# A change to a kernel

A Trainium2 kernel in raw Bass. Each change is traced through the code before it is run; then its result is given, and at the end why.

## The inputs

From the reference program:

~~~python
D_MODEL = 2048
BATCH = 1
SEQ = 256
DEPTH = 1
ATTN_HEADS = 8
ATTN_HEAD_DIM = 128
ATTN_WIDTH = ATTN_HEADS * ATTN_HEAD_DIM
DILATED_PATTERNS = ((128, 1), (512, 4), (2048, 16))
Q_BLOCK = 128
ROPE_THETA = 500000.0
ROT_DIM = ATTN_HEAD_DIM // 4
HGRN_HEADS = 8
HGRN_EXPAND = 128
HGRN_HEAD_V = 128
HGRN_KEY_WIDTH = HGRN_HEADS * HGRN_EXPAND
HGRN_VAL_WIDTH = HGRN_HEADS * HGRN_HEAD_V
HGRN_CHUNK = 64
MIX_WIDTH = ATTN_WIDTH + HGRN_VAL_WIDTH
IN_WIDTH = 3 * ATTN_WIDTH + 2 * HGRN_KEY_WIDTH + 2 * HGRN_VAL_WIDTH
D_FF = 5632
CONV_WIDTH = 3
N_MOD = 6
EPS = 1e-6
kernel_name = "hybrid_dilated_swa_hgrn2_convffn_adaln"
_drawn_inputs = setup_inputs
def setup_inputs(seed: int = 0) -> dict:
    key = jax.random.key(seed)
    ks = jax.random.split(key, 16)
    f32 = jnp.float32
    nrm = lambda k, shape, s: jax.random.normal(k, shape, f32) * s
    x = jax.random.normal(ks[0], (BATCH, SEQ, D_MODEL), f32)
    c = jax.random.normal(ks[1], (BATCH, D_MODEL), f32)
    offset = jax.random.randint(ks[2], (BATCH, 1), 0, 1024, dtype=jnp.int32)
    positions = offset + jnp.arange(SEQ, dtype=jnp.int32)[None, :]
    return {
        "x": x,
        "c": c,
        "positions": positions,
        "w_ada": nrm(ks[3], (DEPTH, D_MODEL, N_MOD * D_MODEL), 0.5 * D_MODEL ** -0.5),
        "b_ada": nrm(ks[4], (DEPTH, N_MOD * D_MODEL), 0.01),
        "norm1_w": 1.0 + nrm(ks[5], (DEPTH, D_MODEL), 0.02),
        "w_in": nrm(ks[6], (DEPTH, D_MODEL, IN_WIDTH), D_MODEL ** -0.5),
        "lb_logits": nrm(ks[7], (DEPTH + 1, HGRN_KEY_WIDTH), 0.5),
        "gnorm_w": 1.0 + nrm(ks[8], (DEPTH, HGRN_HEAD_V), 0.02),
        "w_out": nrm(ks[9], (DEPTH, MIX_WIDTH, D_MODEL), MIX_WIDTH ** -0.5),
        "norm2_w": 1.0 + nrm(ks[10], (DEPTH, D_MODEL), 0.02),
        "w_up": nrm(ks[11], (DEPTH, D_MODEL, 2 * D_FF), D_MODEL ** -0.5),
        "conv_w": nrm(ks[12], (DEPTH, CONV_WIDTH, 2 * D_FF), CONV_WIDTH ** -0.5),
        "conv_b": nrm(ks[13], (DEPTH, 2 * D_FF), 0.01),
        "w_down": nrm(ks[14], (DEPTH, D_FF, D_MODEL), D_FF ** -0.5),
        "final_norm_w": 1.0 + nrm(ks[15], (D_MODEL,), 0.02),
    }
def setup_inputs(seed=0):
    import zlib
    import numpy as np
    out = dict(_drawn_inputs(seed))
    spreads = {}
    factors = {'b_ada': 5.189,
     'norm1_w': 8.0,
     'lb_logits': 7.013,
     'gnorm_w': 8.0,
     'norm2_w': 8.0,
     'conv_b': 39.506,
     'final_norm_w': 7.547}
    for name, (base, spread) in spreads.items():
        noise = np.random.default_rng([zlib.crc32(name.encode()), seed]).standard_normal(out[name].shape)
        drawn = base * np.exp(spread * noise) if base else spread * noise
        out[name] = __import__('jax').numpy.asarray(drawn.astype(out[name].dtype))
    for name, factor in factors.items():
        out[name] = (out[name] * factor).astype(out[name].dtype)
    return out
~~~

## The kernel

This version passes the check below. Parts that the changes do not touch are left out, as marked.

~~~python
from contextlib import ExitStack
import numpy as np
import concourse.bass as bass
from concourse import mybir
F32 = mybir.dt.float32
F32R = mybir.dt.float32r
U8 = mybir.dt.uint8
I32 = mybir.dt.int32
ALU = mybir.AluOpType
ACT = mybir.ActivationFunctionType
AX = mybir.AxisListType
P = 128
SEQ, D, FF = 256, 2048, 5632
KT = D // P
TB = SEQ // P
HEADS, DH = 8, 128
ROT = DH // 4
LEVELS = 8
NF = FF // P
EPS = 1e-6
SCALE = DH ** -0.5
UW = 512
UK = 2
RING = 4
AHEAD = RING
AW = D // 2
HQ, HF, HG, AQ, AK = 0, 8, 16, 24, 32
SH1, SC1, G1, SH2, SC2, G2 = range(6)
GROUPS = (("hq", 0), ("hf", 0), ("hi", 0), ("hq", 1), ("hf", 1), ("hi", 1), ("aq", 0), ("ak", 0), ("av", 0),
          ("aq", 1), ("ak", 1), ("av", 1), ("hg", 0), ("hg", 1))
COLUMN = {"aq": 0, "ak": 1024, "av": 2048, "hq": 3072, "hf": 4096, "hi": 5120, "hg": 6144}
SLOT = {"aq": AQ, "ak": AK, "hq": HQ, "hf": HF}
NG = len(GROUPS)
GROUP = {key: n for n, key in enumerate(GROUPS)}
PROJ_UNITS = NG * 8
OUT0, UP0 = PROJ_UNITS, PROJ_UNITS + 32
HGRN_AT = [8 * (3 + hd) for hd in range(HEADS)]
ATT_AT = (72, 81, 90, 91, 98, 99, 106, 107)
# ... lines 39 to 65 stand in the diff
        self.tiles = 4 if kind == "channel" else 2
        self.unit0, self.tile0, self.pe0, self.ada0, self.chan0 = last
        self.pe_per = units - 1 + self.tiles
# ... lines 69 to 74 left out
        self.kind, self.units, self.tiles, self.pe_per, self.ada = ph.kind, ph.units, ph.tiles, ph.pe_per, ph.ada
        self.unit0, self.tile0 = ph.unit0 + n * ph.units, ph.tile0 + n * ph.tiles
# ... lines 77 to 84 left out
        self.eng, self.sem, self.n, self.base = eng, sem, 0, 0
    def do(self, ins):
        ins.then_inc(self.sem, 1)
        self.n += 1
    def wait(self, but=0):
        self.eng.wait_ge(self.sem, self.base + self.n - but)
    def then(self, ins):
        self.do(ins)
        self.wait()
# ... lines 94 to 98 left out
def constants():
    t, s = np.arange(P)[:, None], np.arange(P)[None, :]
# ... lines 101 to 111 stand in the diff
def build(nc, x, c, positions, w_ada, b_ada, norm1_w, w_in, lb_logits, gnorm_w, w_out,
          norm2_w, w_up, conv_w, conv_b, w_down, final_norm_w, tab_f32, tab_lv, out):
# ... lines 114 to 117 left out
    with ExitStack() as ctx:
        def at(off, name, shape, dt=F32):
            return nc.alloc_sbuf_tensor_at(name, [P] + shape, dt, offset=BASE + off)
        def sem(name):
            return ctx.enter_context(nc.semaphore(name))
        BASE = 16512
        K = 1024
        wraw = at(0, "wraw", [RING, UK, UW])
        araw = at(16 * K, "araw", [RING, AW])
        whi = at(32 * K, "whi", [RING, UK, UW], F32R)
        wlo = at(48 * K, "wlo", [RING, UK, UW], F32R)
# ... lines 129 to 133 left out
        Z = 96 * K
# ... lines 135 to 140 left out
        lvl = at(Z + 67 * K, "lvl", [LEVELS, P])
# ... lines 142 to 160 stand in the diff
        mlo_h = at(Z, "mlo_h", [HEADS, SEQ], F32R)
        mhi_a = at(Z + 24 * K, "mhi_a", [HEADS, SEQ], F32R)
        mlo_a = at(Z + 32 * K, "mlo_a", [HEADS, SEQ], F32R)
# ... lines 164 to 173 left out
        Q = Z + 104 * K
        ident = at(Q, "ident", [P])
        ones = at(Q + 512, "ones", [P])
        evt = at(Z + 111 * K + 864 - 4 * K, "evt", [4, SEQ])
        NPRM = 65 + 4 * 88
# ... lines 179 to 185 stand in the diff
        csilu = small[:, 0:16]
# ... lines 187 to 191 left out
        den = [small[:, 126:128], small[:, 134:136]]
        rden = [small[:, 128:130], small[:, 136:138]]
        epsc = small[:, 130:131]
        epsq = small[:, 131:132]
        oss, ord_ = small[:, 138:154], small[:, 154:170]
        bank = ctx.enter_context(nc.psum_tensor("bank", [P, 8, 512], F32))
        ps = [bank[:, b, :] for b in range(8)]
        col2 = [ps[7][:, 400 + 8 * hh:408 + 8 * hh] for hh in range(3)] + [ps[6][:, 400:408]]
        s_in = sem("s_in")
        s_inc = sem("s_inc")
        s_cst = sem("s_cst")
        s_lvm = sem("s_lvm")
        s_x = sem("s_x")
        s_xre = sem("s_xre")
        s_w = [sem(f"s_w{j}") for j in range(RING)]
        s_as = [sem(f"s_as{j}") for j in range(RING)]
# ... lines 208 to 214 stand in the diff
        s_evt = sem("s_evt")
# ... lines 216 to 222 left out
        s_colr = sem("s_colr")
        s_g1 = sem("s_g1")
        s_v = sem("s_v")
# ... lines 226 to 240 left out
        s_h = sem("s_h")
# ... lines 242 to 249 stand in the diff
        s_scB = sem("s_scB")
        s_mA = sem("s_mA")
        s_mB = sem("s_mB")
        s_cross = sem("s_cross")
        s_crossC = sem("s_crossC")
        s_o = sem("s_o")
        s_oc = sem("s_oc")
# ... lines 257 to 261 left out
        s_S = sem("s_S")
# ... lines 263 to 268 stand in the diff
        s_amh = sem("s_amh")
        s_amix = sem("s_amix")
# ... lines 271 to 275 left out
        s_xr = sem("s_xr")
# ... lines 277 to 286 stand in the diff
            with sp.Fori(0, KT // 2) as r:
                for n, (mod, row) in enumerate(((SH1, 0), (SC1, 0), (SH1, 1), (SC1, 1))):
                    sp.wait_ge(s_ada, r * 4 + (n + 1))
# ... lines 290 to 296 stand in the diff
                row = p % 16 * P
                sp.wait_ge(s_ada, 2 * KT + p + 1)
                sp.dma_start(araw[:, p % RING],
                             w_ada[row:row + P, mod * D + half * AW:mod * D + (half + 1) * AW]).then_inc(s_a[p % RING], 16)
            p = 0
            for v in range(UP0):
# ... lines 303 to 305 left out
                if v < PROJ_UNITS:
                    name, g = GROUPS[v // 8]
                    col = COLUMN[name] + g * UW
                    load(v, w_in[v % 8 * UK * P:(v % 8 + 1) * UK * P, col:col + UW])
                else:
# ... lines 311 to 317 stand in the diff
                sp.wait_ge(s_ada, number + 1)
                src = w_ada[bass.ds(row, P), mod * D + half * AW:mod * D + (half + 1) * AW]
                sp.dma_start(araw[:, slot], src).then_inc(s_a[slot], 16)
            ph = UP
            def pairs(first, last, ada):
                with sp.Fori(first, last) as i:
                    for half in range(2):
                        for j in range(8):
                            load_unit(w_up, i * 16 + (ph.unit0 + half * 8 + j), j % RING, j * UK * P, i * UW + half * FF)
                            if ada and j % 4 == 1:
                                n = half * 2 + j // 4
                                load_ada(i * 4 + (ph.ada0 + n), n, G2, i * (2 * P) + n // 2 * P, n % 2)
# ... lines 330 to 344 left out
        def _(gp):
# ... lines 346 to 358 left out
            for t in range(3):
                gp.dma_start(rows[0:88, 1 + t, :], conv_w[0, t].rearrange("(r p) -> r p", p=P)).then_inc(s_in, 16)
# ... lines 361 to 390 stand in the diff
                    init_half(1)
                for hh in range(2, 6):
                    if s == SUM_AT[hh - 2] + 2:
# ... lines 394 to 401 stand in the diff
                if s == SUM_AT[5] + 3:
                    gp.wait_ge(s_col, 6)
                    init_acc(acc_g2[:], G2, s_accg)
            gp.wait_ge(s_h, 2 * KT)
# ... lines 406 to 411 left out
        def _(act):
# ... lines 413 to 443 left out
            for k in range(KT // 2):
                act.wait_ge(s_xT, k + 1)
# ... lines 446 to 453 stand in the diff
                    act.activation(h[:, k, 0, :], htmp[:, k % 2], ACT.Copy).then_inc(s_hhi, 1)
                    if n == 0 and k % 2 and k // 2 < AHEAD:
# ... lines 456 to 458 left out
            def evacuate(n):
                name, g = GROUPS[n]
                act.wait_ge(s_pe, 8 * n + 8)
                for q in range(2):
                    src = ps[n % 2 * 2 + q]
                    if name in ("hi", "av"):
                        col = (name == "av") * HEADS * DH + g * UW
                        act.activation(vtok[:, q, col:col + UW], src, ACT.Copy).then_inc(s_ev, 1)
                    elif name == "hg":
                        act.activation(gtok[:, q, g * UW:(g + 1) * UW], src, ACT.Silu).then_inc(s_ev, 1)
                    else:
# ... lines 470 to 493 stand in the diff
                        act.wait_ge(s_ev, ev(GROUP["hf", hd // 4]))
                        if hd:
# ... lines 496 to 509 stand in the diff
                        for b in range(TB):
                            st.do(act.activation(osq[:, b], ps[6][:, b * P:(b + 1) * P], ACT.Square,
                                                 accum_out=oss[:, 2 * hd + b:2 * hd + b + 1]))
# ... lines 513 to 517 left out
                for a in range(HEADS):
                    buf, s0 = ATT_BUF[a], ATT_AT[a]
                    before = [e for e in range(a) if ATT_BUF[e] == buf]
                    if s == s0 + 2:
                        act.wait_ge(s_smax, a + 1)
# ... lines 523 to 531 stand in the diff
                            act.wait_ge(s_ao, before[-1] + 1)
                        act.activation(probT[buf][:], ps[ATT_S[a]][:, 0:3 * P], ACT.Copy).then_inc(s_pTc, 1)
# ... lines 534 to 592 left out
        def _(pe):
# ... lines 594 to 640 left out
            def token_unit(n, j, hi, lo, tiles):
                slot = j % RING
                for b in range(TB):
                    out, tok = ps[n % 2 * 2 + b], slice(b * P, (b + 1) * P)
                    for k in range(UK):
                        kk = tiles + k
                        first, end = j == 0 and k == 0, j == 7 and k == UK - 1
                        pe.matmul(out, hi(kk, tok), whi[:, slot, k, :], start=first, stop=False)
                        pe.matmul(out, hi(kk, tok), wlo[:, slot, k, :], start=False, stop=False)
# ... lines 650 to 685 stand in the diff
                    for b in range(TB):
                        col = (4 * half + hd) * DH
                        last = pe.transpose(ps[banks[hd // 2]][:, hd % 2 * SEQ + b * P:hd % 2 * SEQ + (b + 1) * P],
                                            gtok[:, b, col:col + DH], ident[:])
                    if hd % 2:
                        last.then_inc(s_yT, 1)
            def attn_scores(a):
# ... lines 693 to 703 stand in the diff
                    pe.wait_ge(s_pTc, a - 1)
# ... lines 705 to 711 left out
            def attn_out(a):
                cols = slice((HEADS + a) * DH, (HEADS + a + 1) * DH)
                out, pT = ps[ATT_O[a]], probT[ATT_BUF[a]]
                pe.wait_ge(s_ev, ev(GROUP["av", a // 4]))
                pe.wait_ge(s_pTc, a + 1)
                if a == 3:
                    pe.wait_ge(s_oc, HEADS)
                    pe.wait_ge(s_colr, 4)
                elif a > 3:
                    pe.wait_ge(s_amix, a - 1)
                pe.matmul(out[:, 0:SEQ], vtok[:, 0, cols], pT[:, 0:SEQ], start=True, stop=False, skip_group_check=True)
                pe.matmul(out[:, P:SEQ], vtok[:, 1, cols], pT[:, SEQ:], start=False, stop=True,
                          skip_group_check=True).then_inc(s_ao, 1)
            def column_sums(hh):
                pe.wait_ge(s_ada, 2 * KT + 16 * (hh + 1) + 4)
                if hh == 3:
                    pe.wait_ge(s_oc, HEADS)
                for k in range(8):
                    col = hh % 2 * AW + k * P
                    last = pe.matmul(col2[hh][:, k:k + 1], acc[:, col:col + P], ones[:, 0:1], start=True, stop=True)
                last.then_inc(s_col, 1)
# ... lines 733 to 742 left out
            def after(s):
# ... lines 744 to 765 left out
                elif s == 114:
                    pe.wait_ge(s_pTc, HEADS)
                    hgrn_transposes(1, (5, 7))
            for n in range(NG):
                for j in range(8):
# ... lines 771 to 777 stand in the diff
                        token_unit(n, j, lambda kk, tok: h[:, kk, 0, tok], lambda kk, tok: h[:, kk, 1, tok], j * UK)
# ... lines 779 to 787 left out
            for g in range(4):
                for j in range(8):
                    u = OUT0 + 8 * g + j
                    if j == 0:
                        if g == 0:
                            pe.wait_ge(s_hmix, 2)
                        elif g == 1:
# ... lines 795 to 801 stand in the diff
                            pe.wait_ge(s_amix, 2 * pair + 2)
# ... lines 803 to 805 left out
                    after(u)
# ... lines 807 to 813 stand in the diff
                        if j == 0:
                            pe.wait_ge(s_evac, i * 4 + (ph.tile0 + f - reuse + 1 + 4))
                        cols = slice(f * P, (f + 1) * P)
# ... lines 817 to 824 left out
                    if j < ph.units - 1:
                        last.then_inc(s_pe, 1)
                    if between:
                        between(j)
# ... lines 829 to 835 stand in the diff
                            pe.wait_ge(s_evac, i * 2 + (ph.tile0 + b - reuse + 1 + 4))
                        for k in range(UK):
                            kk = j * UK + k
                            first, end = kk == 0, kk == ph.units * UK - 1
# ... lines 840 to 869 left out
        def _(dve):
# ... lines 871 to 893 left out
            def first_sums(r0, r1):
                with dve.Fori(r0, r1) as r:
                    for n in range(4):
# ... lines 897 to 899 left out
                        dve.scalar_tensor_tensor(out=a[:], in0=astart[:, n], scalar=csilu[:, bass.ds(r * 2 + n // 2, 1)],
# ... lines 901 to 914 stand in the diff
                st.then(dve.scalar_tensor_tensor(out=ang, in0=turns, scalar=-part, in1=ang, op0=ALU.mult, op1=ALU.add))
            PI = float(np.float32(3.1415925))
# ... lines 917 to 953 left out
            def lo_part(unit, slot, ready):
                dve.wait_ge(s_hi, unit)
                dve.wait_ge(s_pe, ready)
                dve.tensor_tensor(wlo[:, slot], wraw[:, slot], whi[:, slot].bitcast(F32), ALU.subtract).then_inc(s_lo, 1)
# ... lines 958 to 966 left out
            def second_norm(hh):
                dve.wait_ge(s_col, hh + 1)
                cols = slice(hh % 2 * 8, hh % 2 * 8 + 8)
                if hh < 2:
                    dve.tensor_copy(B2[:, cols], col2[hh]).then_inc(s_colr, 1)
# ... lines 972 to 992 stand in the diff
                    st.wait()
                elif l == LEVELS - 2:
                    ins.then_inc(s_lvB, 1)
# ... lines 996 to 1042 stand in the diff
                                  ALU.subtract).then_inc(s_amix, 1)
            def hgrn_gated(half):
                dve.wait_ge(s_ev, ev(GROUP["hg", half]))
# ... lines 1046 to 1058 left out
            def out_columns(g):
                dve.wait_ge(s_xre, 16)
                dve.wait_ge(s_g1, 2 if g < 2 else 4)
                dve.wait_ge(s_pe, OUT0 + 8 * g + 8)
                for b in range(TB):
                    cols = slice(g * UW, (g + 1) * UW)
                    st.wait()
                    dve.tensor_tensor(ytmp[:], ps[g % 2 * 2 + b], g1b[:, cols], ALU.mult).then_inc(s_evac, 1)
                    dve.wait_ge(s_evac, 2 * g + b + 1 + 4)
                    st.do(dve.tensor_tensor(x1[:, b, cols], x1[:, b, cols], ytmp[:], ALU.add))
            dve.wait_ge(s_lvm, 1)
# ... lines 1070 to 1077 stand in the diff
                for hd in range(HEADS):
                    if s == HGRN_AT[hd]:
                        first_level(hd)
                    elif s in (HGRN_AT[hd] + 1, HGRN_AT[hd] + 2, HGRN_AT[hd] + 3):
                        l = 2 * (s - HGRN_AT[hd])
                        level(hd, l - 1)
# ... lines 1084 to 1089 stand in the diff
                    st.then(dve.reciprocal(ord_, ord_))
                for a in range(HEADS):
# ... lines 1092 to 1105 left out
                for hh in range(4):
                    if s == SUM_AT[hh] + 2:
                        second_norm(hh)
# ... lines 1109 to 1116 stand in the diff
            h_tiles(1, lambda k: ps[4 + (k // 2) % 4][:, (k % 2) * SEQ:(k % 2 + 1) * SEQ], A2, B2,
                    lambda k: KT // 2 + k // 2 + 1)
# ... lines 1119 to 1229 left out
def kernel(**inputs):
# ... lines 1231 to 1236 left out
    f32, lv = constants()
    for name, a in [(n, _np.ascontiguousarray(inputs[n])) for n in _INS] + [("tab_f32", f32), ("tab_lv", lv)]:
        arrays[f"in_{name}"] = a
        args.append(nc.dram_tensor(f"in_{name}", a.shape, _mybir.dt.from_np(a.dtype), kind="ExternalInput").ap())
    args.append(nc.dram_tensor("out_0", (1, SEQ, D), _mybir.dt.float32, kind="ExternalOutput").ap())
# ... lines 1242 to 1244 left out
~~~

## The check

Each version is built for the chip and then run in the instruction-level simulator with its race detector on. The run must end, and the outputs must be finite and agree with the reference within bounds. A version can fail by a data race, a semaphore race, a deadlock, NaN or inf, wrong values, a read of memory that it has not written, or a refusal by the build. The simulator fills memory that was never written with NaN and refuses most reads of bytes that still belong to an earlier tile.

## Change 1, to the kernel above

~~~diff
--- before.py
+++ after.py
@@ -39,27 +39,20 @@
 ATT_S = (7, 7, 5, 7, 5, 7, 5, 7)
 ATT_O = (7, 7, 4, 6, 4, 6, 4, 6)
 ATT_BUF = (0, 0, 1, 0, 1, 0, 1, 0)
-ROPES = tuple(8 * GROUP[key] + 8 for key in (("aq", 0), ("ak", 0), ("aq", 1), ("ak", 1)))
+ROPE_OF = (("aq", 0), ("ak", 0), ("aq", 1), ("ak", 1))
+ROPES = tuple(8 * GROUP[key] + 8 for key in ROPE_OF)
 OUT_PAIRS = (0, 1, 2, 4, 5, 3, 6, 7)
 HALVES = ((SH2, 0), (SH2, 1), (SC2, 0), (SC2, 1), (G1, 0), (G1, 1))
 def piece_steps():
-    at = [3 + k for k in range(5)]
-    for n, count in enumerate((8, 8, 5, 5, 5, 5, 5, 5, 5, 5, 6, 6, 7), 1):
-        at += [8 * n + k * 8 // count for k in range(count)]
-    return at + [OUT0 + k for k in range(16)]
+    at = [3 + k for k in range(5)] + [8 + k for k in range(16)]
+    for n in range(3, 11):
+        at += [8 * n + k for k in (1, 4, 6, 7)]
+    for n in range(11, 14):
+        at += [8 * n + k for k in (0, 1, 2, 3, 4, 5, 6)]
+    return at + [OUT0 + k for k in (0, 1, 3, 4, 5, 6)] + [OUT0 + 7 + k for k in range(16)]
 PIECE_AT = piece_steps()
 assert len(PIECE_AT) == 96
-SUM_AT = [PIECE_AT[16 * hh + 15] + 2 for hh in range(4)] + [117, 130]
-def on_pool(v):
-    if v < 4 or v >= UP0 - 4:
-        return False
-    if v >= OUT0:
-        return v % 2 == 1
-    return v % 8 not in (2, 6) and not (v // 8 in (7, 8, 10, 11) and v % 8 == 4)
-LO_COUNT = []
-for _v in range(UP0 + 4):
-    LO_COUNT.append(1 + sum(on_pool(w) == on_pool(_v) for w in range(_v)))
-POOL_LO = sum(on_pool(w) for w in range(UP0 + 4))
+SUM_AT = [PIECE_AT[16 * hh + 15] + 2 for hh in range(4)] + [120, 136]
 class Phase:
     def __init__(self, kind, groups, units, ada, last):
         self.kind, self.groups, self.units, self.ada = kind, groups, units, ada
@@ -101,11 +94,10 @@
     def mult(d):
         return ((d >= 0) & (d <= 128)).astype(int) + ((d >= 0) & (d % 4 == 0)) + ((d >= 0) & (d % 16 == 0))
     m = np.concatenate([mult(t - s), mult(t - s + P), mult(t - s)], 1).astype(np.float32)
-    neg = np.where(m > 0, 0, -1e30).astype(np.float32)
-    freq = np.zeros((P, 1), np.float32)
+    lnm = np.where(m > 0, np.log(np.maximum(m, 1)) / SCALE, -1e30).astype(np.float32)
     inv = (1.0 / (np.float32(500000.0) ** (np.arange(0, ROT, 2, dtype=np.float32) / np.float32(ROT)))).astype(np.float32)
-    freq[:ROT, 0] = np.concatenate([-inv, inv])
-    f32 = np.concatenate([np.eye(P, dtype=np.float32), neg, m, freq], 1)
+    freq = np.tile(np.concatenate([-inv, inv]), P // ROT)[:, None]
+    f32 = np.concatenate([np.eye(P, dtype=np.float32), lnm, freq], 1)
     s, t = np.arange(P)[:, None], np.arange(P)[None, :]
     lv = [(s == t)] + [((s >> (l + 1)) == (t >> (l + 1))) & ((s >> l) % 2 == 0) & ((t >> l) % 2 == 1) for l in range(LEVELS - 1)]
     return f32, np.stack(lv, 1).reshape(P, LEVELS * P).astype(np.float32)
@@ -142,19 +134,19 @@
         proj = at(Z, "proj", [40, SEQ])
         gtok = at(Z + 16 * K, "gtok", [TB, HEADS * DH])
         vtok = at(Z + 40 * K, "vtok", [TB, 2 * HEADS * DH])
-        qp = at(Z + 56 * K, "qp", [LEVELS, SEQ])
-        ks = at(Z + 64 * K, "ks", [LEVELS, SEQ])
+        qk = at(Z + 56 * K, "qk", [LEVELS, 2, SEQ])
         amat = at(Z + 72 * K, "amat", [3 * P])
         smask = [at(Z + 73 * K + 512, "smask", [3 * P]), at(Z + 64 * K, "smask1", [3 * P])]
         prob = [at(Z + 75 * K, "prob", [3 * P]), at(Z + 65 * K + 512, "prob1", [3 * P])]
         probT = [at(Z + 76 * K + 512, "probT", [3 * P]), at(Z + 67 * K, "probT1", [3 * P])]
         tot = at(Z + 78 * K, "tot", [1024])
         lvm = at(Z + 82 * K, "lvm", [LEVELS, P], U8)
-        tab = at(Z + 83 * K, "tab", [6 * P + 1])
+        tab = at(Z + 83 * K, "tab", [3 * P + 1])
         cosr = at(Z + 86 * K + 512, "cosr", [SEQ])
         sinr = at(Z + 87 * K + 512, "sinr", [SEQ])
-        rsw = at(Z + 88 * K + 512, "rsw", [4, SEQ])
-        rtmp = at(Z + 88 * K + 512, "rtmp", [2, SEQ])
+        turn0 = at(Z + 88 * K + 512, "turn0", [SEQ])
+        turn1 = at(Z + 89 * K + 512, "turn1", [SEQ])
+        rtmp = at(Z + 90 * K + 512, "rtmp", [2, SEQ])
         osq = at(Z + 92 * K + 512, "osq", [TB, DH])
         acc = at(Z + 94 * K, "acc", [D])
         mhi_h = at(Z + 8 * K, "mhi_h", [HEADS, SEQ], F32R)
@@ -179,7 +171,8 @@
         prm = at(Q + K, "prm", [NPRM])
         small = at(Q + K + 4 * NPRM + 28, "small", [192])
         assert Q + K + 4 * NPRM + 28 + 192 * 4 <= Z + 107 * K + 864 and BASE + Z + 111 * K + 864 <= 229368
-        neg, mult, freq = tab[:, 0:3 * P], tab[:, 3 * P:6 * P], tab[:, 6 * P:6 * P + 1]
+        lnm, freq = tab[:, 0:3 * P], tab[:, 3 * P:3 * P + 1]
+        qp, ks = qk[:, :, 0], qk[:, :, 1]
         n1w, n2w, lbl = prm[:, 16:32], prm[:, 32:48], prm[:, 48:64]
         gn = prm[:, 64:65]
         cw, cb = prm[:, 65:65 + 264], prm[:, 65 + 264:65 + 352]
@@ -208,7 +201,6 @@
         s_a = [sem(f"s_a{j}") for j in range(RING)]
         s_hi = sem("s_hi")
         s_lo = sem("s_lo")
-        s_lop = sem("s_lop")
         s_ada = sem("s_ada")
         s_pe = sem("s_pe")
         s_ev = sem("s_ev")
@@ -242,8 +234,11 @@
         s_ang = sem("s_ang")
         s_cs = sem("s_cs")
         s_sw = sem("s_sw")
+        s_turned = sem("s_turned")
         s_rope = sem("s_rope")
         s_tot = sem("s_tot")
+        s_ks = sem("s_ks")
+        s_mC = sem("s_mC")
         s_lvA = sem("s_lvA")
         s_lvB = sem("s_lvB")
         s_scA = sem("s_scA")
@@ -263,6 +258,7 @@
         s_smax = sem("s_smax")
         s_prob = sem("s_prob")
         s_pn = sem("s_pn")
+        s_rden = sem("s_rden")
         s_pT = sem("s_pT")
         s_pTc = sem("s_pTc")
         s_ao = sem("s_ao")
@@ -277,10 +273,16 @@
         s_prod = sem("s_prod")
         s_fin = sem("s_fin")
         s_out = sem("s_out")
-        def lo_done(eng, v):
-            eng.wait_ge(s_lop if on_pool(v) else s_lo, LO_COUNT[v])
         def ev(n):
             return 2 * n + 2
+        first_of = [0]
+        for l in range(LEVELS - 1):
+            first_of.append(first_of[-1] + 4 * (P >> l))
+        def factors(l):
+            return tot[:, first_of[l]:first_of[l + 1]]
+        def decays(l):
+            n = P >> l
+            return tot[:, first_of[l] + 1:first_of[l] + 4 * n - 1].rearrange("p (c x) -> p c x", c=2)[:, :, ::2].rearrange("p c n -> p n c")
         block = ctx.enter_context(nc.Block())
         @block.sync
         def _(sp):
@@ -290,7 +292,7 @@
                     sp.dma_start(astart[:, n], w_ada[bass.ds(r * (2 * P) + row * P, P), mod * D:(mod + 1) * D]).then_inc(s_as[n], 16)
             def load(v, src):
                 if v >= RING:
-                    lo_done(sp, v - RING)
+                    sp.wait_ge(s_lo, v - RING + 1)
                 sp.dma_start(wraw[:, v % RING], src.rearrange("(k p) n -> p k n", p=P)).then_inc(s_w[v % RING], 16)
             def load_piece(p):
                 mod, half = HALVES[p // 16]
@@ -311,7 +313,7 @@
                     pair, col = OUT_PAIRS[v % 8], (v - OUT0) // 8 * UW
                     load(v, w_out[pair * UK * P:(pair + 1) * UK * P, col:col + UW])
             def load_unit(w, unit, slot, k0, col):
-                sp.wait_ge(s_lo, unit + (1 - RING - POOL_LO))
+                sp.wait_ge(s_lo, unit + (1 - RING))
                 src = w[k0:k0 + UK * P, bass.ds(col, UW)].rearrange("(k p) n -> p k n", p=P)
                 sp.dma_start(wraw[:, slot], src).then_inc(s_w[slot], 16)
             def load_ada(number, slot, mod, row, half):
@@ -361,30 +363,29 @@
             gp.dma_start(rows[0:88, 4, :], conv_b.rearrange("o (r p) -> (o r) p", p=P)).then_inc(s_in, 16)
             gp.dma_start(tab[:], tab_f32[:, P:]).then_inc(s_in, 16)
             gp.dma_start(lvl[:].rearrange("p l t -> p (l t)"), tab_lv).then_inc(s_in, 16)
-            gp.dma_start(rtmp[0:ROT, 0, :].bitcast(I32), positions.to_broadcast([ROT, SEQ])).then_inc(s_in, 16)
+            gp.dma_start(rtmp[:, 0, :].bitcast(I32), positions.to_broadcast([P, SEQ])).then_inc(s_in, 16)
             gp.memset(epsq, EPS * DH).then_inc(s_cst, 1)
             gp.memset(amat[:], 0.0).then_inc(s_cst, 1)
             gp.memset(tot[:], 1.0).then_inc(s_cst, 1)
             gp.wait_ge(s_in, 7 * 16)
             gp.tensor_copy(lvm[:], lvl[:]).then_inc(s_lvm, 1)
-            def rope(r):
-                key = (("aq", 0), ("ak", 0), ("aq", 1), ("ak", 1))[r]
-                first = SLOT[key[0]] + 4 * key[1]
-                heads = proj[0:ROT, first:first + 4, :]
-                sin, cos = (a[0:ROT].unsqueeze(1).to_broadcast([ROT, 4, SEQ]) for a in (sinr, cosr))
-                gp.wait_ge(s_cs, 2)
-                gp.wait_ge(s_ev, ev(GROUP[key]))
-                gp.wait_ge(s_sw, 32 * (r + 1))
-                st.do(gp.tensor_tensor(rsw[0:ROT], rsw[0:ROT], sin, ALU.mult))
-                st.then(gp.tensor_tensor(heads, heads, cos, ALU.mult))
-                gp.tensor_tensor(heads, heads, rsw[0:ROT], ALU.add).then_inc(s_rope, 1)
+            def gather(r):
+                name, g = ROPE_OF[r]
+                half = ROT // 2
+                gp.wait_ge(s_ev, ev(GROUP[name, g]))
+                if r:
+                    gp.wait_ge(s_rope, 64 * r)
+                for e in range(4):
+                    head, row = proj[:, SLOT[name] + 4 * g + e, :], e * ROT
+                    gp.dma_start(turn0[row:row + ROT], head[0:ROT]).then_inc(s_sw, 16)
+                    gp.dma_start(turn1[row:row + half], head[half:ROT]).then_inc(s_sw, 16)
+                    gp.dma_start(turn1[row + half:row + ROT], head[0:half]).then_inc(s_sw, 16)
+            def scatter(r):
+                name, g = ROPE_OF[r]
+                gp.wait_ge(s_turned, r + 1)
+                for e in range(4):
+                    gp.dma_start(proj[0:ROT, SLOT[name] + 4 * g + e, :], turn0[e * ROT:(e + 1) * ROT]).then_inc(s_rope, 16)
             for s in range(UP0):
-                v = s + AHEAD
-                if on_pool(v):
-                    slot = v % RING
-                    gp.wait_ge(s_hi, v + 1)
-                    gp.wait_ge(s_pe, s + 1)
-                    gp.tensor_tensor(wlo[:, slot], wraw[:, slot], whi[:, slot].bitcast(F32), ALU.subtract).then_inc(s_lop, 1)
                 if s == 2:
                     gp.wait_ge(s_red, 8)
                     init_half(0)
@@ -394,8 +395,10 @@
                         gp.wait_ge(s_col, hh - 1)
                         init_half(hh)
                 for r in range(4):
-                    if s == ROPES[r] + 2:
-                        rope(r)
+                    if s == ROPES[r]:
+                        gather(r)
+                    elif s == ROPES[r] + 3:
+                        scatter(r)
                 if s == 115:
                     gp.wait_ge(s_ao, HEADS)
                     gp.dma_start(x1[:], x_tok).then_inc(s_xre, 16)
@@ -446,8 +449,8 @@
                 act.activation(xT[:, 2 * k:2 * k + 2, :], ps[4 + k % 4][:, :].rearrange("p (a t) -> p a t", a=2),
                                ACT.Copy).then_inc(s_xTc, 1)
             act.wait_ge(s_ang, 1)
-            act.activation(sinr[0:ROT], sinr[0:ROT], ACT.Sin).then_inc(s_cs, 1)
-            act.activation(cosr[0:ROT], cosr[0:ROT], ACT.Sin).then_inc(s_cs, 1)
+            act.activation(sinr[:], sinr[:], ACT.Sin).then_inc(s_cs, 1)
+            act.activation(cosr[:], cosr[:], ACT.Sin).then_inc(s_cs, 1)
             def h_hi(n):
                 for k in range(KT):
                     act.wait_ge(s_ht, n * KT + k + 1)
@@ -470,24 +473,11 @@
                         first = SLOT[name] + 4 * g + 2 * q
                         func = {"hq": ACT.Silu, "hf": ACT.Sigmoid, "aq": ACT.Copy, "ak": ACT.Copy}[name]
                         act.activation(proj[:, first:first + 2, :], src.rearrange("p (a t) -> p a t", a=2), func).then_inc(s_ev, 1)
-            def swap_rows(r):
-                key = (("aq", 0), ("ak", 0), ("aq", 1), ("ak", 1))[r]
-                first = SLOT[key[0]] + 4 * key[1]
-                act.wait_ge(s_ev, ev(GROUP[key]))
-                if r:
-                    act.wait_ge(s_rope, r)
-                else:
-                    act.wait_ge(s_cs, 2)
-                act.dma_start(rsw[0:ROT // 2], proj[ROT // 2:ROT, first:first + 4, :]).then_inc(s_sw, 16)
-                act.dma_start(rsw[ROT // 2:ROT], proj[0:ROT // 2, first:first + 4, :]).then_inc(s_sw, 16)
             for s in range(UP0):
                 v = s + AHEAD
                 hi_part(v % RING, (v // RING + 1) * 16, s + 1)
                 if s % 8 == 7 and s < PROJ_UNITS:
                     evacuate(s // 8)
-                for r in range(4):
-                    if s == ROPES[r]:
-                        swap_rows(r)
                 for hd in range(HEADS):
                     s0 = HGRN_AT[hd]
                     if s == s0 - 1:
@@ -496,14 +486,25 @@
                             act.wait_ge(s_lvA, hd)
                         else:
                             act.wait_ge(s_lb, 1)
-                        act.activation(tot[:, 0:4 * P].rearrange("p (n c) -> p n c", c=4)[:, :, 1:3],
-                                       proj[:, HF + hd, :].rearrange("p (n c) -> p n c", c=2), ACT.Identity,
+                        sig = proj[:, HF + hd, :]
+                        act.activation(decays(0), sig.rearrange("p (n c) -> p n c", c=2), ACT.Identity,
                                        bias=lb[:, hd:hd + 1], scale=one_lb[:, hd:hd + 1]).then_inc(s_tot, 1)
+                    if s == s0:
+                        act.wait_ge(s_tot, hd + 1)
+                        if hd:
+                            act.wait_ge(s_cross, hd)
+                        act.activation(ks[:, 0].rearrange("p (n c) -> p n c", c=2), decays(0), ACT.Identity,
+                                       bias=ones[:, 0:1], scale=-1.0).then_inc(s_ks, 1)
                     elif s == s0 + 8:
-                        act.wait_ge(s_cross, hd + 1)
+                        act.wait_ge(s_scB, hd + 1)
                         if hd:
                             act.wait_ge(s_o, hd)
-                        act.activation(amat[:, P:2 * P], ps[6][:, 0:P], ACT.Copy).then_inc(s_crossC, 1)
+                        for b in range(TB):
+                            for r0, w, col in ((0, 32, 0), (64, 32, 0), (0, 64, 1)):
+                                src = ps[5][r0:r0 + w, (2 * col + b) * P + r0 + w:(2 * col + b) * P + r0 + 2 * w]
+                                act.activation(amat[r0:r0 + w, b * P + r0 + w:b * P + r0 + 2 * w], src, ACT.Copy).then_inc(s_mC, 1)
+                        act.wait_ge(s_cross, hd + 1)
+                        act.activation(amat[:, 2 * P:], ps[6][:, 0:P], ACT.Copy).then_inc(s_crossC, 1)
                     elif s == s0 + 11:
                         act.wait_ge(s_o, hd + 1)
                         st.wait()
@@ -523,9 +524,13 @@
                         if before:
                             act.wait_ge(s_pT, before[-1] + 1)
                         act.activation(prob[buf][:, 0:P], smask[buf][:, 0:P], ACT.Exp, bias=mx[buf][:, 0:1],
-                                       scale=SCALE).then_inc(s_prob, 1)
+                                       scale=SCALE, accum_out=den[buf][:, 0:1]).then_inc(s_prob, 1)
                         act.activation(prob[buf][:, P:], smask[buf][:, P:], ACT.Exp, bias=mx[buf][:, 1:2],
-                                       scale=SCALE).then_inc(s_prob, 1)
+                                       scale=SCALE, accum_out=den[buf][:, 1:2]).then_inc(s_prob, 1)
+                    elif s == s0 + 4:
+                        act.wait_ge(s_rden, a + 1)
+                        act.activation(prob[buf][:, 0:P], prob[buf][:, 0:P], ACT.Copy, scale=rden[buf][:, 0:1]).then_inc(s_pn, 1)
+                        act.activation(prob[buf][:, P:], prob[buf][:, P:], ACT.Copy, scale=rden[buf][:, 1:2]).then_inc(s_pn, 1)
                     elif s == s0 + 6:
                         act.wait_ge(s_pT, a + 1)
                         if before:
@@ -650,36 +655,39 @@
                         last = pe.matmul(out, lo(kk, tok), whi[:, slot, k, :], start=False, stop=end)
                 last.then_inc(s_pe, 1)
             def scores_a(hd):
+                pe.wait_ge(s_ks, hd + 1)
                 pe.wait_ge(s_lvA, hd + 1)
                 if hd:
                     pe.wait_ge(s_mB, hd)
-                for b in range(TB):
-                    tok = slice(b * P, (b + 1) * P)
-                    pe.matmul(ps[4 + b][:, 0:P], ks[:, 0, tok], proj[:, HQ + hd, tok], start=True, stop=True)
-                    for l in range(3):
-                        last = pe.matmul(ps[4 + b][:, (l + 1) * P:(l + 2) * P], ks[:, l, tok], qp[:, l, tok],
-                                         start=True, stop=True)
+                    pe.wait_ge(s_mC, 6 * hd)
+                for i in range(4):
+                    for b in range(TB):
+                        tok = slice(b * P, (b + 1) * P)
+                        q = qp[:, i - 1, tok] if i else proj[:, HQ + hd, tok]
+                        col = (i % 2 * 2 + b) * P
+                        last = pe.matmul(ps[4 + i // 2][:, col:col + P], ks[:, max(i - 1, 0), tok], q, start=True, stop=True)
                 last.then_inc(s_scA, 1)
             def scores_b(hd):
                 pe.wait_ge(s_lvB, hd + 1)
                 pe.wait_ge(s_mA, hd + 1)
                 if hd:
                     pe.wait_ge(s_oc, hd)
-                for b in range(TB):
-                    tok = slice(b * P, (b + 1) * P)
-                    for l in range(3, 7):
-                        last = pe.matmul(ps[4 + b][:, (l - 3) * P:(l - 2) * P], ks[:, l, tok], qp[:, l, tok],
-                                         start=True, stop=True)
+                for i in range(4):
+                    for b in range(TB):
+                        tok = slice(b * P, (b + 1) * P)
+                        col = (i % 2 * 2 + b) * P
+                        last = pe.matmul(ps[4 + i // 2][:, col:col + P], ks[:, 3 + i, tok], qp[:, 3 + i, tok], start=True, stop=True)
                 last.then_inc(s_scB, 1)
                 pe.matmul(ps[6][:, 0:P], ks[:, 7, 0:P], qp[:, 7, P:SEQ], start=True, stop=True).then_inc(s_cross, 1)
             def hgrn_out(hd):
                 cols = slice(hd * DH, (hd + 1) * DH)
                 pe.wait_ge(s_ev, ev(GROUP["hi", hd // 4]))
                 pe.wait_ge(s_mB, hd + 1)
+                pe.wait_ge(s_mC, 6 * hd + 6)
                 pe.wait_ge(s_crossC, hd + 1)
                 pe.matmul(ps[6][:, 0:P], amat[:, 0:P], vtok[:, 0, cols], start=True, stop=True)
-                pe.matmul(ps[6][:, P:SEQ], amat[:, P:2 * P], vtok[:, 0, cols], start=True, stop=False)
-                pe.matmul(ps[6][:, P:SEQ], amat[:, 2 * P:], vtok[:, 1, cols], start=False, stop=True).then_inc(s_o, 1)
+                pe.matmul(ps[6][:, P:SEQ], amat[:, 2 * P:], vtok[:, 0, cols], start=True, stop=False)
+                pe.matmul(ps[6][:, P:SEQ], amat[:, P:2 * P], vtok[:, 1, cols], start=False, stop=True).then_inc(s_o, 1)
             def hgrn_transposes(half, banks):
                 pe.wait_ge(s_y, 8 * half + 8)
                 for hd in range(4):
@@ -693,11 +701,12 @@
                 q_h, k_h = proj[:, AQ + a, :], proj[:, AK + a, :]
                 out = ps[ATT_S[a]]
                 pe.wait_ge(s_ev, ev(GROUP["ak", a // 4]))
-                pe.wait_ge(s_rope, 2 * (a // 4) + 2)
+                pe.wait_ge(s_rope, 64 * (2 * (a // 4) + 2))
                 if a == 0:
                     pe.wait_ge(s_colr, 3)
                 elif a == 2:
                     pe.wait_ge(s_mB, HEADS)
+                    pe.wait_ge(s_mC, 6 * HEADS)
                 elif a in (1, 3):
                     pe.wait_ge(s_amix, a // 2 + 1)
                 else:
@@ -771,7 +780,7 @@
                     u = 8 * n + j
                     if j == 0 and n >= 2:
                         pe.wait_ge(s_ev, ev(n - 2))
-                    lo_done(pe, u)
+                    pe.wait_ge(s_lo, u + 1)
                     if n == 0:
                         pe.wait_ge(s_h, UK * (j + 1))
                     if GROUPS[n][0] in ("hi", "av", "hg"):
@@ -795,7 +804,7 @@
                             pe.wait_ge(s_ev, ev(NG - 1))
                         else:
                             pe.wait_ge(s_evac, 2 * (g - 1) + 4)
-                    lo_done(pe, u)
+                    pe.wait_ge(s_lo, u + 1)
                     pair = OUT_PAIRS[j]
                     if g == 0:
                         if pair < 4:
@@ -807,7 +816,7 @@
             def channel_group(ph, i, h_done, bank0=0, reuse=4, between=None):
                 for j in range(ph.units):
                     slot = (ph.unit0 + j) % RING
-                    pe.wait_ge(s_lo, i * ph.units + (ph.unit0 + j + 1 - POOL_LO))
+                    pe.wait_ge(s_lo, i * ph.units + (ph.unit0 + j + 1))
                     pe.wait_ge(s_h, h_done + UK * (j + 1))
                     for f in range(4):
                         out = ps[bank0 + f]
@@ -829,7 +838,7 @@
             def down_group(ph, i, hi, lo, unit0, bank0, reuse, ready):
                 for j in range(ph.units):
                     slot = (unit0 + j) % RING
-                    pe.wait_ge(s_lo, i * ph.units + (ph.unit0 + j + 1 - POOL_LO))
+                    pe.wait_ge(s_lo, i * ph.units + (ph.unit0 + j + 1))
                     pe.wait_ge(s_h, ready(j))
                     for b in range(TB):
                         if j == 0:
@@ -901,14 +910,14 @@
                                                  in1=a[:], op0=ALU.mult, op1=ALU.add).then_inc(s_ada, 1)
             first_sums(0, 2)
             x_normed(x0, x0, 0).then_inc(s_xn, 1)
-            posf, ang, turns, wrap = rtmp[0:ROT, 0, :], sinr[0:ROT], cosr[0:ROT], rtmp[0:ROT, 1, :]
+            posf, ang, turns, wrap = rtmp[:, 0, :], sinr[:], cosr[:], rtmp[:, 1, :]
             MAGIC = 1.5 * 2 ** 23
             T1 = 6.28125
             T2 = float(np.float32(np.round((2 * np.pi - T1) * 2 ** 20) / 2 ** 20))
             T3 = 2 * np.pi - T1 - T2
             dve.wait_ge(s_in, 7 * 16)
             st.then(dve.tensor_copy(wrap, posf.bitcast(I32)))
-            st.then(dve.tensor_scalar(ang, wrap, freq[0:ROT], None, ALU.mult))
+            st.then(dve.tensor_scalar(ang, wrap, freq, None, ALU.mult))
             st.then(dve.tensor_scalar(turns, ang, 1.0 / (2 * np.pi), MAGIC, ALU.mult, ALU.add))
             st.then(dve.tensor_scalar(turns, turns, -MAGIC, None, ALU.add))
             for part in (T1, T2, T3):
@@ -972,21 +981,14 @@
                 else:
                     dve.scalar_tensor_tensor(out=A2[:, cols], in0=col2[hh], scalar=1.0, in1=n2w[:, cols],
                                              op0=ALU.add, op1=ALU.mult).then_inc(s_colr, 1)
-            first_of = [0]
-            for l in range(LEVELS - 1):
-                first_of.append(first_of[-1] + 4 * (P >> l))
-            def totals(l):
-                return tot[:, first_of[l]:first_of[l + 1]].rearrange("p (n c) -> p n c", c=4)
             def level(hd, l):
                 w, n = 1 << l, P >> l
-                halves = (lambda a: a.rearrange("p (n two w) -> p n two w", two=2, w=w))
-                by_first = totals(l)[:, :, 0:2].unsqueeze(3).to_broadcast([P, n, 2, w])
-                by_second = totals(l)[:, :, 2:4].unsqueeze(3).to_broadcast([P, n, 2, w])
                 if l < LEVELS - 2:
-                    both = tot[:, first_of[l]:first_of[l + 1]].rearrange("p (n two c) -> p n two c", two=2, c=4)
-                    st.do(dve.tensor_tensor(totals(l + 1)[:, :, 1:3], both[:, :, :, 1], both[:, :, :, 2], ALU.mult))
-                st.do(dve.tensor_tensor(halves(qp[:, l + 1]), halves(qp[:, l]), by_first, ALU.mult))
-                ins = dve.tensor_tensor(halves(ks[:, l + 1]), halves(ks[:, l]), by_second, ALU.mult)
+                    first, second = (factors(l)[:, e:e + 2 * n:2].rearrange("p (n c) -> p n c", c=2) for e in (1, 2 * n))
+                    st.do(dve.tensor_tensor(decays(l + 1), first, second, ALU.mult))
+                both = (lambda a: a.rearrange("p a (m w) -> p (a m) w", w=w))
+                ins = dve.tensor_tensor(both(qk[:, l + 1]), both(qk[:, l]), factors(l).unsqueeze(2).to_broadcast([P, 4 * n, w]),
+                                        ALU.mult)
                 if l == 1:
                     ins.then_inc(s_lvA, 1)
                     dve.wait_ge(s_lvA, hd + 1)
@@ -996,47 +998,44 @@
                 else:
                     st.then(ins)
             def first_level(hd):
-                f_h = totals(0)[:, :, 1:3]
                 pairs = (lambda a: a.rearrange("p (n c) -> p n c", c=2))
                 dve.wait_ge(s_ev, ev(GROUP["hq", hd // 4]))
                 dve.wait_ge(s_tot, hd + 1)
                 if hd:
                     dve.wait_ge(s_cross, hd)
-                st.do(dve.tensor_scalar(pairs(ks[:, 0]), f_h, -1.0, 1.0, ALU.mult, ALU.add))
-                st.then(dve.tensor_tensor(pairs(qp[:, 0]), pairs(proj[:, HQ + hd, :]), f_h, ALU.mult))
+                st.then(dve.tensor_tensor(pairs(qp[:, 0]), pairs(proj[:, HQ + hd, :]), decays(0), ALU.mult))
+                dve.wait_ge(s_ks, hd + 1)
                 level(hd, 0)
             def collect(hd, part):
                 dve.wait_ge((s_scA, s_scB)[part], hd + 1)
                 if part == 0 and hd:
                     dve.wait_ge(s_o, hd)
-                for lv in range(4):
-                    for b in range(TB):
-                        ins = dve.copy_predicated(amat[:, 2 * b * P:(2 * b + 1) * P], lvm[:, 4 * part + lv, :],
-                                                  ps[4 + b][:, lv * P:(lv + 1) * P])
-                        if lv < 3 or b == 0:
-                            st.do(ins)
-                            if lv or b:
-                                st.wait(1)
-                        else:
-                            ins.then_inc((s_mA, s_mB)[part], 1)
+                for i in range(2 if part else 4):
+                    ins = dve.copy_predicated(amat[:, 0:2 * P].rearrange("p (b t) -> p b t", b=TB),
+                                              lvm[:, 4 * part + i, :].unsqueeze(1).to_broadcast([P, TB, P]),
+                                              ps[4 + i // 2][:, i % 2 * 2 * P:(i % 2 * 2 + 2) * P].rearrange("p (b t) -> p b t", b=TB))
+                    if i < (1 if part else 3):
+                        st.then(ins)
+                    else:
+                        ins.then_inc((s_mA, s_mB)[part], 1)
+            def turn(r):
+                dve.wait_ge(s_cs, 2)
+                dve.wait_ge(s_sw, 192 * (r + 1))
+                st.do(dve.tensor_tensor(turn0[:], turn0[:], cosr[:], ALU.mult))
+                st.then(dve.tensor_tensor(turn1[:], turn1[:], sinr[:], ALU.mult))
+                dve.tensor_tensor(turn0[:], turn0[:], turn1[:], ALU.add).then_inc(s_turned, 1)
             def softmax_max(a):
                 buf = ATT_BUF[a]
                 m, sm = mx[buf], smask[buf]
                 dve.wait_ge(s_S, a + 1)
-                st.then(dve.tensor_tensor(sm[:], ps[ATT_S[a]][:, 0:3 * P], neg, ALU.add))
+                st.then(dve.tensor_tensor(sm[:], ps[ATT_S[a]][:, 0:3 * P], lnm, ALU.add))
                 st.do(dve.tensor_reduce(m[:, 0:1], sm[:, 0:P], AX.X, ALU.max))
                 st.then(dve.tensor_reduce(m[:, 1:2], sm[:, P:], AX.X, ALU.max))
                 dve.tensor_scalar(m, m, -SCALE, None, ALU.mult).then_inc(s_smax, 1)
             def softmax_sum(a):
                 buf = ATT_BUF[a]
-                pr, d, rd = prob[buf], den[buf], rden[buf]
                 dve.wait_ge(s_prob, 2 * a + 2)
-                st.then(dve.tensor_tensor(pr[:], pr[:], mult, ALU.mult))
-                st.do(dve.tensor_reduce(d[:, 0:1], pr[:, 0:P], AX.X, ALU.add))
-                st.then(dve.tensor_reduce(d[:, 1:2], pr[:, P:], AX.X, ALU.add))
-                st.then(dve.reciprocal(rd, d))
-                dve.tensor_scalar(pr[:, 0:P], pr[:, 0:P], rd[:, 0:1], None, ALU.mult).then_inc(s_pn, 1)
-                dve.tensor_scalar(pr[:, P:], pr[:, P:], rd[:, 1:2], None, ALU.mult).then_inc(s_pn, 1)
+                dve.reciprocal(rden[buf], den[buf]).then_inc(s_rden, 1)
             def attn_low(a):
                 dve.wait_ge(s_amh, a + 1)
                 dve.tensor_tensor(mlo_a[:, a, :], ps[ATT_O[a]][:, 0:SEQ], mhi_a[:, a, :].bitcast(F32),
@@ -1070,8 +1069,7 @@
             dve.wait_ge(s_cst, 5)
             for s in range(UP0):
                 v = s + AHEAD
-                if not on_pool(v):
-                    lo_part(v + 1, v % RING, s + 1)
+                lo_part(v + 1, v % RING, s + 1)
                 for hd in range(HEADS):
                     if s == HGRN_AT[hd] + 8:
                         collect(hd, 1)
@@ -1084,6 +1082,9 @@
                         level(hd, l)
                     elif s == HGRN_AT[hd] + 5:
                         collect(hd, 0)
+                for r in range(4):
+                    if s == ROPES[r] + 2:
+                        turn(r)
                 if s == HGRN_AT[HEADS - 1] + 14:
                     dve.wait_ge(s_oc, HEADS)
                     dve.wait_ge(s_ort, 1)
@@ -1109,8 +1110,9 @@
                 for p in range(len(PIECE_AT)):
                     if s == PIECE_AT[p]:
                         piece(p)
-                if s >= OUT0 and s % 8 == 7:
-                    out_columns((s - OUT0) // 8)
+                if s in (OUT0 + 10, OUT0 + 17, OUT0 + 25):
+                    out_columns((s - OUT0 - 8) // 8)
+            out_columns(3)
             st.wait()
             dve.sem_inc(s_ms, 1)
             x_normed(xn, x1, 1).then_inc(s_xn, 1)
~~~

### Trace

1. Hunks in order.
 - Constants: `piece_steps` and `SUM_AT` move; `on_pool` and `LO_COUNT` go. `neg` and `mult` become `lnm`; `freq` covers 128 partitions.
 - Buffers: `qp`/`ks` become views of `qk`; `tab` shrinks; `turn0`, `turn1` and a moved `rtmp` replace `rsw`.
 - Semaphores: `s_lop` goes; `s_turned`, `s_ks`, `s_mC`, `s_rden` come. `factors`/`decays` give `tot` a new layout.
 - sp: waits on `s_lo`. gp: `gather`/`scatter` DMAs replace `rope`, and the lo work leaves.
 - act: full-width sin/cos, `ks[:, 0]`, six `amat` copies, `accum_out` and probability scaling.
 - pe: score columns regrouped over banks 4 and 5, `amat` order changed, new waits.
 - dve: merged `level`, shorter `collect`, `turn`, `softmax_sum` cut to a reciprocal, `out_columns` moved.

2. Pieces. 5 + 16 + 8·4 + 3·7 + 6 + 16 = 96, so the assert holds. Piece 15 is at 18, so `SUM_AT[0]` = 20. Piece 31 is index 10 of the fours: 8·5+6 = 46, sum 48. Piece 47 is index 26: n = 9, third k, 78, sum 80. Piece 63 is at 99, sum 101. Before the change, piece 47 was at 65 and its sum at 67. The move past 72 is taken up in step 9.

3. `tot` layout. `first_of[7]` = 4·254 = 1016, inside 1024. At l = 0, n = 128: `decays(0)` takes columns 1..510, split into two runs of 255, every second one: 1,3,…,255 and 256,258,…,510. The q factors are (1, first) and the k factors (second, 1), as before. At l = 6, n = 2: columns 1,3 and 4,6. `level` multiplies 1,3,… by 2n,2n+2,…, which are each pair's two decays. The `qk` groups number 2·(256/w) = 4n. The remaining columns come from `gp.memset(tot[:], 1.0)`. The arithmetic agrees.

4. Does `ks[:, 0]` have its writer ordered? ACT waits `s_tot` hd+1 and `s_cross` hd, then increments `s_ks`. `first_level` and `scores_a` both wait `s_ks` hd+1. The previous reads by PE and DVE precede `s_cross` hd. Closed. `qk` spans Z+56K..72K; `smask1`..`probT1` at 64K..68.5K now overlie levels 4 to 6. `attn_scores(2)` waits `s_mB` 8, after `s_scB` 8, so those levels have been consumed.

5. RoPE. One `gather` issues 12 DMAs, 192 on `s_sw`; `turn` waits 192(r+1). `scatter` gives 64 on `s_rope`, and the next `gather` waits 64r before reusing `turn0`. PE waits 128 or 256. Each count can only be met by complete transfers. `rtmp` ends at Z+92.5K, where `osq` starts.

6. Softmax. Adding ln(m)/SCALE before the scaled exponential gives m·exp, and masked entries give 0. `accum_out` fills both `den` columns before `s_prob` 2a+2, the reciprocal raises `s_rden`, and ACT then scales and raises `s_pn` twice. No order is missing here.

7. Does the `amat` split keep its values right? For mask 6 the rectangles are rows 0-31, columns 32-63 and rows 64-95, columns 96-127; for mask 7, rows 0-63, columns 64-127. The sources are bank 5, columns b·128 and (2+b)·128, matching `scores_b` for i = 2, 3. `hgrn_out` uses [0:P], [P:2P] and [2P:] consistently. Start partitions are 0 and 64. Values close.

8. Is the `amat` split ordered? At s0+8 ACT runs `act.wait_ge(s_scB, hd + 1)`, then `s_o` hd when hd > 0, then writes `amat[r0:r0 + w, ...]`. At the same step DVE runs `collect(hd, 1)`: it waits only `s_scB` hd+1 and issues two `copy_predicated` instructions whose output is all of `amat[:, 0:2 * P]`. For hd = 0, s = 32: ACT writes rows 0-31, columns 32-63, inside DVE's output of 128 rows by 256 columns. Neither waits on the other: `s_mB` is waited by PE and not by ACT here, and `s_mC` by PE and not by DVE. The step's `lo_part` waits an ACT hi part issued before these copies, so it does not order them. PE's `s_mA` wait orders only part 0 before `s_scB`. The PSUM reads are apart (DVE bank 4, ACT bank 5), but the SBUF destinations overlap. The masks name other elements, yet the operand covers them; the parent kept even DVE's own disjoint-mask copies of one block ordered with `st.wait(1)`, and the new code uses `st.then`. The Trainium overview warns that engines are independent and that unsynchronised concurrent access to one memory is a hazard. The Trainium skill does not say whether a predicated write leaves unselected bytes untouched. So two engines write overlapping ranges unordered, from the first head on.

9. The late sum. `attn_scores(0)` waits `s_colr` 3, whose third increment is `second_norm(2)`, needing `column_sums(2)`. That waits `s_ada` 32+48+4 = 84, reached by piece 47 at DVE step 78. ACT at step 74 (`ATT_AT[0]` + 2) waits `s_smax` 1, which needs those scores. DVE step 78 starts with `lo_part(83, ...)`, which waits `s_hi` 83, made by ACT step 78. ACT is held at 74 at the latest, so the cycle closes wherever the unseen PE lines issue the scores. Before the change, piece 47 at 65 preceded all of this. This is a second fault: a hang near step 74.

10. Remaining places. PE's `s_lo` counts u+1 match one `lo_part` per unit. `out_columns(0)` at OUT0+10 waits OUT0+8 units; group 2 waits `s_evac` 8, from `out_columns(1)` at OUT0+17, with no sign of a cycle there.

11. Weighing. The hang of step 9 rests on waits alone and should hold on every schedule, but the run must first execute step 32, where the `amat` writes of ACT and DVE meet unordered for head 0. A detector that compares access ranges should report that first. If it honours the predicate, the hang at about step 74 would come instead. The forecast is a data race on `amat`, with deadlock as the close alternative.

Verdict before the run: it fails with a data race (chance of passing: 4 in 100).

### Result

The version failed with a data race.

~~~text
RaceCondition: Single-core race (core 0)
WRITE(amat_69) without proper synchronization with prior op WRITE(amat_69) which is Activation instruction #87, but this WRITE is only synchronized with Activation instructions through #86.
Prior Instruction I-1650 : ACT Activation wait:S[s_scB]>=1 out=[dt.float32@amat_69_set+32:[[384, 32], [1, 32]]] in=[dt.float32@bank_set+2592:[[4096, 32], [1, 32]], 0, 1, 0] func=ActivationFunctionType.Copy  update:S[s_mC]++1
Current Instruction I-8325 : DVE CopyPredicated wait:S[s_scB]>=1 out=[dt.float32@amat_69_set:[[384, 128], [1, 256]]] in=[dt.uint8@lvm_77_set+512:[[1024, 128], [0, 2], [1, 128]], dt.float32@bank_set+2048:[[4096, 128], [1, 256]]]  update:S[s_v]++1
~~~

## Trying a fix

Step 8 found this: ACT #87, row 0 column 32 of `amat_69`, and DVE I-8325 share only `s_scB` >= 1. ACT must wait `s_mB`. Step 9's hang also needs mending: piece 47 must precede step 72, and piece 63, likely, the output of head 3 near 97.

~~~diff
--- before.py
+++ after.py
@@ -47,8 +47,8 @@
     at = [3 + k for k in range(5)] + [8 + k for k in range(16)]
     for n in range(3, 11):
-        at += [8 * n + k for k in (1, 4, 6, 7)]
+        at += [8 * n + k for k in (0, 1, 3, 4, 6)]
     for n in range(11, 14):
-        at += [8 * n + k for k in (0, 1, 2, 3, 4, 5, 6)]
-    return at + [OUT0 + k for k in (0, 1, 3, 4, 5, 6)] + [OUT0 + 7 + k for k in range(16)]
+        at += [8 * n + k for k in (0, 1, 2, 4, 6)]
+    return at + [OUT0 + k for k in (1, 3, 5, 6)] + [OUT0 + 7 + k for k in range(16)]
 PIECE_AT = piece_steps()
 assert len(PIECE_AT) == 96
@@ -498,4 +498,5 @@
                     elif s == s0 + 8:
                         act.wait_ge(s_scB, hd + 1)
+                        act.wait_ge(s_mB, hd + 1)
                         if hd:
                             act.wait_ge(s_o, hd)
~~~

`s_mB` follows both predicated copies, and DVE needs no later ACT work to raise it, so the overlap closes without a cycle. Pieces total 5 + 16 + 40 + 15 + 4 + 16 = 96; 47 lands at 65 and 63 at 90, giving sums at 67 and 92, and the tail stays. Left-out step numbers around the late gate sums, and the `ACT.Copy` scaling with a tensor scale, remain the risks. Chance of passing: 74 in 100.

The patched version passed the check.

The run confirms the two patches together; neither was tested alone, and nothing was run on a chip. The `s_mB` wait cures the race and gives up the overlap of ACT's copies with `collect(hd, 1)`. Steps 24 to 87 return to five pieces per eight. "must precede step 72" is too loose: `second_norm(2)` stands four steps after piece 47, and `softmax_max(0)` at DVE step 73 already waits for the scores, so piece 47 has to stand at step 68 or before. The bound comes from the wait of `attn_scores(0)` for `s_colr` 3; `col2[2]` and these scores share bank 7, so that wait cannot simply be dropped. The call site of `attn_out(3)` was a guess.

## Why change 1 failed

The detector compares whole output ranges and ignores the predicate: that rule comes from the message, where a predicated write counts over its full block. Before the change ACT wrote only `amat[:, P:2 * P]`, while DVE wrote the columns on either side of it. Harm on a chip is unclear: masks 4 and 5 select no element of ACT's rectangles, and the PSUM banks differ.

The trace in hindsight. The forecast was right. Step 8 decided it, and the result settles its doubt whether the detector honours the predicate: it does not.

Step 10 is false in "group 2 waits `s_evac` 8, from `out_columns(1)`": 2·(2 − 1) + 4 = 6, reached by `out_columns(0)`; 8 belongs to group 3. No conclusion changes.

Step 9's hang recounts correctly (84, piece 47 at 78, `s_hi` 83), though DVE stops at step 75 on `s_hi` 80 at the latest; left-out lines decide whether a wait stops it sooner. No run showed it. The patched version lacks its cycle: piece 47 at 65 puts `second_norm(2)` at DVE step 69, before step 72.

To carry over. When part of a predicated merge moves to another engine, compare the full output ranges of both writers, not only the elements the masks select, and look for a wait that joins the two engines.
